# A change to a kernel

A Trainium2 kernel in Tile. Each change is traced through the code before it is run; then its result is given, and at the end why.

## The inputs

From the reference program:

~~~python
D_MODEL = 1024
BATCH = 1
SEQ = 512
DEPTH = 1
PLE_DIM = 256
D_FF = 4 * D_MODEL
EPS = 1e-6
RET_HEADS = 4
RET_DK = 128
RET_DV = 256
RET_CHUNK = 128
RET_QK = RET_HEADS * RET_DK
RET_V = RET_HEADS * RET_DV
ATT_PATTERNS = ((128, 1), (512, 4), (2048, 16))
N_GROUPS = len(ATT_PATTERNS)
ATT_HEADS = 4
ATT_HD = 128
ATT_W = ATT_HEADS * ATT_HD
ROPE_THETA = 10000.0
N_BRANCH = 2
IN_SIZES = (RET_QK, RET_QK, RET_V, RET_V,
            N_GROUPS * ATT_W, N_GROUPS * ATT_W, N_GROUPS * ATT_W,
            N_BRANCH * D_MODEL)
D_IN = int(sum(IN_SIZES))
IN_OFFSETS = tuple(int(o) for o in np.cumsum(IN_SIZES)[:-1])
kernel_name = "hybrid_gated_retention_dilated_attn_block"
_drawn_inputs = setup_inputs
def setup_inputs(seed: int = 0) -> dict:
    key = jax.random.key(seed)
    ks = jax.random.split(key, 20)
    f32 = jnp.float32
    def nrm(k, shape, scale):
        return jax.random.normal(k, shape, f32) * scale
    def gain(k, shape):
        return 1.0 + 0.02 * jax.random.normal(k, shape, f32)
    return {
        "x": nrm(ks[0], (BATCH, SEQ, D_MODEL), 1.0),
        "p": nrm(ks[1], (DEPTH, BATCH, SEQ, PLE_DIM), 1.0),
        "w_in": nrm(ks[2], (DEPTH, D_MODEL, D_IN), D_MODEL ** -0.5),
        "b_gate": nrm(ks[3], (DEPTH, N_BRANCH * D_MODEL), 0.01),
        "g_mix": gain(ks[4], (DEPTH, D_MODEL)),
        "q_gain": gain(ks[5], (DEPTH, N_GROUPS, ATT_HD)),
        "k_gain": gain(ks[6], (DEPTH, N_GROUPS, ATT_HD)),
        "ret_gn": gain(ks[7], (DEPTH, RET_V)),
        "w_ret_out": nrm(ks[8], (DEPTH, RET_V, D_MODEL), RET_V ** -0.5),
        "w_att_out": nrm(ks[9], (DEPTH, ATT_W, D_MODEL), ATT_W ** -0.5),
        "w_o": nrm(ks[10], (DEPTH, D_MODEL, D_MODEL), D_MODEL ** -0.5),
        "g_mlp": gain(ks[11], (DEPTH, D_MODEL)),
        "w_up": nrm(ks[12], (DEPTH, D_MODEL, D_FF), D_MODEL ** -0.5),
        "w_down": nrm(ks[13], (DEPTH, D_FF, D_MODEL), D_FF ** -0.5),
        "g_ple": gain(ks[14], (DEPTH, D_MODEL)),
        "w_ple_proj": nrm(ks[15], (DEPTH, PLE_DIM, D_MODEL), PLE_DIM ** -0.5),
        "w_ple_gate": nrm(ks[16], (DEPTH, D_MODEL, D_MODEL), D_MODEL ** -0.5),
    }
def setup_inputs(seed=0):
    import zlib
    import numpy as np
    out = dict(_drawn_inputs(seed))
    spreads = {}
    factors = {'b_gate': 28.29,
     'g_mix': 4.202,
     'q_gain': 39.781,
     'k_gain': 39.525,
     'ret_gn': 21.755,
     'g_mlp': 12.223,
     'g_ple': 200.0,
     'p': 8.0,
     'w_ple_proj': 8.0,
     'w_ple_gate': 8.0}
    for name, (base, spread) in spreads.items():
        noise = np.random.default_rng([zlib.crc32(name.encode()), seed]).standard_normal(out[name].shape)
        drawn = base * np.exp(spread * noise) if base else spread * noise
        out[name] = __import__('jax').numpy.asarray(drawn.astype(out[name].dtype))
    for name, factor in factors.items():
        out[name] = (out[name] * factor).astype(out[name].dtype)
    return out
~~~

## The kernel

This version passes the check below. Parts that the changes do not touch are left out, as marked.

~~~python
from contextlib import ExitStack
import numpy as np
import concourse.bacc as bacc
import concourse.bass as bass
import concourse.tile as tile
from concourse import mybir
from concourse.bass_utils import run_bass_kernel_spmd
from concourse.masks import make_identity
F32 = mybir.dt.float32
F32R = mybir.dt.float32r
AF = mybir.ActivationFunctionType
ALU = mybir.AluOpType
AX = mybir.AxisListType
P = 128
S = 512
D = 1024
NT = S // P
KD = D // P
DFF = 4 * D
NF = DFF // 512
H = 4
HD = 128
NG = 3
DIL = 4
# ... lines 25 to 28 left out
SEVEN = ((1, 0), (5, 0), (1, 1), (5, 1), (2, 0), (3, 0), (3, 1), (6, 0), (6, 1), (2, 1), (7, None), (4, None))
BANK = {1: "b", 2: "a", 3: "c", 4: "b", 5: "c", 6: "b", 7: "b"}
FACTOR = {1: "B11", 2: "B21", 3: "B22", 4: "T4", 5: "T1", 6: "T2", 7: "T3"}
HALVES = ((1, 0), (1, 1), (5, 0), (5, 1)) + SEVEN[4:]
LEFT = {1: 0, 2: 1, 4: 2, 7: 3, 5: 4, 6: 5, 3: 6}
RQ, RK, RV, RG = 0, 512, 1024, 2048
AQ, AK, AV = 3072, 4608, 6144
GR, GA = 7680, 8704
def shape_constants():
# ... lines 38 to 41 left out
    rope = np.power(10000.0, (-np.arange(0, HD, 2, dtype=f) / f(HD)).astype(np.float64)).astype(f)
    cst = np.zeros((2, S, 2, HD), f)
# ... lines 44 to 55 left out
    dec = np.zeros((P, P + 2 * NT * H), f)
    dec[:, :P] = i <= j
    for h in range(H):
        past = log_g[h] * (np.arange(NT)[None] * P + i + 1)
        dec[:, P + h : P + NT * H : H] = np.exp(-past) * HD ** -0.5
        dec[:, P + NT * H + h :: H] = EPS * np.exp(-2 * past)
    turned = np.ascontiguousarray(cst[1].transpose(1, 2, 0)).reshape(2 * HD, S)
    return {"c_rot": cst.reshape(2 * S, 2 * HD), "c_turn": turned, "c_mask": mask, "c_dec": dec}
def R(ap):
    return ap.bitcast(F32R)
class Block:
    def __init__(self, ctx, tc, a):
        self.tc, self.nc, self.a = tc, tc.nc, a
        pool = lambda n, b, **k: ctx.enter_context(tc.tile_pool(name=n, bufs=b, **k))
        self.const = pool("const", 1)
# ... lines 71 to 74 left out
        self.tabp = pool("tabp", 4)
# ... lines 76 to 78 left out
        self.dram = pool("dram", 1, space=bass.MemoryType.DRAM)
        self.n = 0
        self.ev = 0
        self.clock = 0
        self.queue = []
        self.done = set()
        self.pinned = False
        self.hook = None
        self.chained, self.added = {}, {}
        self.spare = False
        self.plan, self.raws, self.loaded, self.used = [], [], [], 0
# ... lines 90 to 95 stand in the diff
        if key is not None:
            self.done.add(key)
    def tick(self):
        self.clock += 1
        if self.clock % self.PACE:
            return
        for _ in range(self.PACE):
            i = next((i for i, (ready, _, _) in enumerate(self.queue) if ready <= self.clock), None)
            if i is None:
                return
            self.pop(i)
    def force(self, key):
        while key not in self.done:
            self.pop(0)
    def nm(self, s):
        self.n += 1
        return f"{s}{self.n}"
    def big(self, s="b"):
        return self.bigp.tile([P, 4, 512], F32, tag="big", name=self.nm(s))
    def tmp(self, s="t"):
        return self.tmpp.tile([P, 512], F32, tag="tmp", name=self.nm(s))
    def small(self, w, s="s"):
        return self.sm.tile([P, w], F32, tag=f"sm{w}", name=self.nm(s))
    def bank(self, s="pa"):
        return self.psa.tile([P, 512], F32, tag="psa", name=self.nm(s))
    def gbank(self, s="pg"):
        return self.psg.tile([P, 512], F32, tag="psg", name=self.nm(s))
    def evac(self, out, in_, scale=None):
        self.ev ^= 1
        if self.ev or self.spare:
            self.nc.scalar.activation(out, in_, AF.Copy, **({} if scale is None else {"scale": scale}))
        elif scale is not None:
            self.nc.vector.tensor_scalar(out, in_, scale, None, op0=ALU.mult)
        else:
            self.nc.vector.tensor_copy(out, in_)
    AHEAD = 2
    def plan_rows(self, w, c0, nk, r0=0, g0=None):
        for u in range(nk // 2):
            self.plan.append((w[r0 + 256 * u : r0 + 256 * (u + 1), c0 : c0 + 512], None if g0 is None else g0 + 2 * u))
    def plan_seven(self, w, r0, c1, c2, order, vector=()):
        cols = (c1, c2)
        q = lambda i, j, u: w[r0 + 512 * i + 256 * u : r0 + 512 * i + 256 * (u + 1), cols[j] : cols[j] + 512]
        n = len(self.plan)
        units = [(FACTOR[m], v) for m, u in order for v in ((0, 1) if u is None else (u,))]
        at = lambda name, u: n + units.index((name, u))
        for name, u in units:
            if name == "T1":
                src = q(0, 1, u) if name in vector else (q(0, 1, u), q(0, 0, u))
                if name in vector:
                    self.added[at("B11", u)] = at("T1", u), at("B11", u)
            elif name == "T4" and name in vector:
                self.added[max(at("B21", u), at("T2", u))] = at("T2", u), at("B21", u)
                src = (None, at("T2", u))
            elif name[0] == "B":
                src = q(int(name[1]) - 1, int(name[2]) - 1, u)
            else:
                prev, ij = {"T2": ("T1", (1, 1)), "T3": ("B22", (0, 1)), "T4": ("T2", (1, 0))}[name]
                k = at(prev, u)
                self.chained[k] = q(*ij, u)
                src = (None, k)
            self.plan.append((src, None))
    def plan_cols(self, w, c0, nk, g0=None):
        for u in range(nk // 4):
            self.plan.append((w[512 * u : 512 * (u + 1), c0 : c0 + 256], None if g0 is None else g0 + 4 * u))
    def fetch(self, n):
        while len(self.raws) < min(len(self.plan), n):
            src, g0 = self.plan[len(self.raws)]
            add = None
            if isinstance(src, tuple):
                src, add = src[0], src[1:]
# ... lines 166 to 214 left out
    def mm3(self, ps, sh, sl, mh, ml, first, last, more=False):
        t = self.nc.tensor
        t.matmul(ps, sh, mh, start=first, stop=False, skip_group_check=more)
        t.matmul(ps, sh, ml, start=False, stop=False, skip_group_check=more)
        t.matmul(ps, sl, mh, start=False, stop=last, skip_group_check=more)
    def rows_gemm(self, act, nk, consume, group=2, need=None, halves=False, bank=None):
        banks = [None] * NT
        nu = nk // 2
        for u0 in range(0, nu, group):
            us = self.units(min(group, nu - u0))
            for t in range(NT):
                if need is not None:
                    need(t, u0)
                if u0 == 0:
                    banks[t] = (bank or self.gbank)()
                cols = [slice(0, 512)] if not (halves and t == NT - 1) else [slice(0, 256), slice(256, 512)]
                for c in cols:
                    if c.start:
                        banks[t] = self.gbank()
                    for u, (wh, wl) in enumerate(us):
                        for k in range(2):
                            kk = 2 * (u0 + u) + k
                            sh, sl = self.stat(act, kk, t)
                            self.mm3(banks[t][:, c], sh, sl, wh[:, k, c], wl[:, k, c], kk == 0, kk == nk - 1)
                        if u0 + u < nu - 1:
                            self.tick()
                    if u0 + len(us) == nu:
                        if len(cols) > 1:
                            consume(t, banks[t], c)
                        else:
                            consume(t, banks[t])
                        self.tick()
# ... lines 247 to 271 left out
    def rstd(self, ss, w, count, eps=EPS):
# ... lines 273 to 276 left out
    def split_T(self, src, t, gcol, c, dst, bank=None):
# ... lines 278 to 312 left out
    def gain_T(self, x, t, h, dst, key, lag, bank=None):
        y = x[:, h * 512 : (h + 1) * 512]
        self.later(lag, lambda: self.split_T([y], t, None, 4 * h, dst, bank), (key, t, h))
    def turn(self, x, out, goff):
        ps = self.bank("pt")
        for k in range(4):
            self.nc.tensor.transpose(ps[:, k * P : (k + 1) * P], x[:, k * P : (k + 1) * P], self.ident)
        g = self.gcol[:, goff : goff + 4].unsqueeze(2).to_broadcast([P, 4, P])
        self.nc.vector.tensor_tensor(out, ps.rearrange("p (k t) -> p k t", k=4), g, op=ALU.mult)
# ... lines 322 to 336 left out
    def setup(self):
# ... lines 338 to 341 left out
        for u in range(KD // 2):
            src, _ = self.plan[u]
            raw = self.wraw.tile([P, 1024], F32, tag="raw", name=self.nm("raw")).rearrange("p (k n) -> p k n", k=2)
            for k in range(2):
                c = slice((2 * u + k) * P, (2 * u + k + 1) * P)
                first = u == 0 and k == 0
# ... lines 348 to 369 left out
        for _ in range(WARM):
# ... lines 371 to 373 left out
    def load_tables(self):
        nc, a = self.nc, self.a
        self.rot_c = self.big("rotc")
        rc = self.rot_c.rearrange("p (s u) (v e) -> p s (u v) e", s=2, v=2)
        self.rc = rc
# ... lines 379 to 391 left out
        self.hT = self.new_act(2, "h")
# ... lines 393 to 439 left out
        self.pT = [[self.tmp(n) for _ in range(2)] for n in ("ph", "plo")]
# ... lines 441 to 470 left out
        self.r_square, self.r_minus = self.r_more[:, 0], self.r_more[:, 1]
        nc.gpsimd.tensor_tensor(self.r_square, self.r, self.r, op=ALU.mult)
# ... lines 473 to 476 left out
        self.r_free = self.tabp.tile([P, S], F32, tag="tab", name="r_free")
        self.nc.sync.dma_start(self.r_free, self.r_dram.rearrange("t c -> c t").to_broadcast([P, S]))
    def rotate(self, zn, C, Sn, out=None):
        nc = self.nc
        t1, t2 = self.tmp("ro"), self.tmp("ro")
        o = self.tmp("ro") if out is None else out
        v4 = lambda ap: ap.rearrange("p (h e) -> p h e", h=H)
        bc = lambda ap, w: ap.unsqueeze(1).to_broadcast([P, H, w])
        nc.vector.tensor_tensor(v4(t1), v4(zn), bc(C, HD), op=ALU.mult)
        for half in range(2):
            o0, i0 = half * 64, 64 - half * 64
            nc.vector.tensor_tensor(v4(t2)[:, :, o0 : o0 + 64], v4(zn)[:, :, i0 : i0 + 64],
                                    bc(Sn[:, o0 : o0 + 64], 64), op=ALU.mult)
        nc.vector.tensor_tensor(o, t1, t2, op=ALU.add)
        return o
    def heads_T(self, rots, perm, lag):
        out = self.big("hT")
        def head(h):
            ps = self.bank("ph")
            for t in range(NT):
                self.nc.tensor.transpose(ps[:, t * P : (t + 1) * P], rots[t][:, h * HD : (h + 1) * HD], self.ident)
            if perm:
                self.evac(out[:, h].rearrange("p (r l) -> p r l", r=DIL), ps.rearrange("p (l r) -> p r l", r=DIL))
            else:
                self.evac(out[:, h], ps)
        for h in range(H):
            self.later(lag, lambda h=h: head(h))
        return out
    def tables(self, g, n):
        C = self.tabp.tile([P, NT, HD], F32, tag="tab", name=self.nm("C"))
        Sn = self.tabp.tile([P, NT, HD], F32, tag="tab", name=self.nm("S"))
        for o, part, gi in ((C, 0, 2 * n), (Sn, 1, 2 * n + 1)):
            ins = self.nc.vector.tensor_tensor(
                o, self.rc[:, 0, :, part * HD : (part + 1) * HD],
                self.gains[:, g, gi].unsqueeze(1).to_broadcast([P, NT, HD]), op=ALU.mult)
            self.tc.keep_in_program_order(ins)
        return C, Sn
    def att_proj(self, g, n):
# ... lines 515 to 518 left out
        if n == 0:
            self.rq = self.const.tile([P, NT, H], F32, name=f"rq{g}")
        def consume(t, ps):
            ss, v = self.small(H, "ss"), self.small(H, "v")
            r = self.rq[:, t] if n == 0 else self.small(H, "r")
            j = self.tmp("j")
            for h in range(H):
                c = slice(h * HD, (h + 1) * HD)
                nc.scalar.activation(j[:, c], ps[:, c], AF.Square, accum_out=ss[:, h : h + 1])
            C, Sn = tabs[0]
            rots.append(self.rotate(ps, C[:, t], Sn[:, t]))
            sums.append((ss, v, r))
            if n == 0 and g:
                factor(t)
            elif n:
                factor(t)
                if t:
                    scale(t - 1)
                if t == NT - 1:
                    scale(t)
            elif t == NT - 2:
                self.token_squares(0)
            elif t == NT - 1:
                self.token_squares(2)
                self.token_factors()
                for i in range(NT):
                    factor(i)
                self.ahead(4)
        def factor(t):
            ss, v, r = sums[t]
            if n == 0:
                nc.vector.tensor_scalar(v, ss, self.floor_q[:, t : t + 1], None, op0=ALU.add)
            else:
                nc.vector.tensor_scalar(v, ss, 1.0 / HD, self.floor[:, t : t + 1], op0=ALU.mult, op1=ALU.add)
            nc.gpsimd.tensor_tensor(r, v, self.mhalf[:, :H], op=ALU.pow)
        def scale(t):
            o = rots[t].rearrange("p (h e) -> p h e", h=H)
            nc.vector.tensor_tensor(o, o, sums[t][2].unsqueeze(2).to_broadcast([P, H, HD]), op=ALU.mult)
        if lazy:
            self.first_panel(consume, lambda: tabs.append(self.tables(g, n)))
        else:
            self.rows_gemm(self.hT, KD, consume)
        if n == 0 and g:
            self.strided_factors(g)
        return self.heads_T(rots, g > 0, 16 if lazy else 12)
    def strided_factors(self, g):
        d = self.dram.tile([S, H], F32, name=f"rq_dram{g}", tag=f"rq_dram{g}")
        src, self.rq = self.rq, self.const.tile([P, NT, H], F32, name=f"rqs{g}")
# ... lines 567 to 576 stand in the diff
        sv = s[:, : nh * w].rearrange("p (h e) -> p h e", h=nh)
        nc.vector.tensor_tensor(sv, sc[:, : nh * w].rearrange("p (h e) -> p h e", h=nh),
                                mask.unsqueeze(1).to_broadcast([P, nh, w]), op=ALU.add)
        mx = self.small(nh, "mx")
        nc.vector.tensor_reduce(mx, sv, axis=AX.X, op=ALU.max)
        nc.vector.scalar_tensor_tensor(m, mx, -1.0, r, op0=ALU.mult, op1=ALU.mult)
        if past is not None:
            nc.vector.tensor_tensor(m, m, past, op=ALU.min)
        for h in range(nh):
            c = slice(h * w, (h + 1) * w)
            nc.scalar.activation(e[:, c], s[:, c], AF.Exp, bias=m[:, h : h + 1], scale=r[:, h : h + 1],
                                 accum_out=l[:, h : h + 1])
        return e
    def transpose4(self, e, out=None):
        ps = self.bank("pe")
        for k in range(4):
            self.nc.tensor.transpose(ps[:, k * P : (k + 1) * P], e[:, k * P : (k + 1) * P], self.ident)
        pT = self.tmp("pT") if out is None else out
        self.evac(pT, ps)
        return pT
    def attention(self):
        nc = self.nc
# ... lines 599 to 650 stand in the diff
            es = []
            wide = g == 0 and r > 0
            if not wide:
                sc = self.bank("sc")
                for h in range(H):
                    nc.tensor.matmul(sc[:, h * P : (h + 1) * P], qT[:, h, rs], kT[:, h, rs], start=True, stop=True)
                es.append(self.softmax(sc, P, H, self.mask[:, 128 * (g + 1) : 128 * (g + 2)], rq[:, r], m, l,
                                       None if past is None else past[:, r, 0]))
                self.es[g, r] = es[0]
            else:
                for hp in range(2):
                    sc = self.bank("sc")
                    for h in range(2):
                        nc.tensor.matmul(sc[:, h * 256 : (h + 1) * 256], qT[:, 2 * hp + h, rs],
                                         kT[:, 2 * hp + h, (r - 1) * P : (r + 1) * P], start=True, stop=True)
# ... lines 666 to 687 stand in the diff
                self.oT.append(self.big("oT"))
            oT = self.oT[0]
            po = self.bank("po")
            wide = g == 0 and r > 0
            for h in range(H):
                if wide:
# ... lines 694 to 701 stand in the diff
            pv = po.rearrange("p (h i) -> p h i", h=H)
            if g > 0:
                rs = oT[:, :, r * P : (r + 1) * P]
                nc.vector.tensor_tensor(rs, rs, pv, op=ALU.add)
            else:
# ... lines 707 to 719 stand in the diff
            self.force(("sc", g, r))
        t3 = lambda s: self.sm.tile([P, NT, H], F32, tag="sm16", name=self.nm(s))
        f, l = t3("f"), st[:, :, 1]
        nc.vector.tensor_tensor(f, st[:, :, 0], past[:, :, 0], op=ALU.subtract)
        nc.scalar.activation(f, f, AF.Exp)
        w = t3("w")
        nc.vector.tensor_tensor(w, f, past[:, :, 1], op=ALU.mult)
        nc.vector.tensor_tensor(l, l, w, op=ALU.add)
        if g == NG - 1:
            inv = t3("inv")
            nc.vector.reciprocal(inv, l)
            nc.vector.tensor_tensor(f, f, inv, op=ALU.mult)
            for r in range(NT):
                e = self.es[g, r]
                for h in range(H):
                    c = slice(h * P, (h + 1) * P)
                    nc.scalar.activation(e[:, c], e[:, c], AF.Copy, scale=inv[:, r, h : h + 1])
        wide = self.const.tile([P, H * NT], F32, name=f"wide{g}")
# ... lines 738 to 740 left out
        def turn():
            ps = self.bank("pc")
            nc.tensor.transpose(ps[: H * NT, :P], wide, self.ident)
            turned = self.turned[: H * NT]
            nc.scalar.activation(turned, ps[: H * NT, :P], AF.Copy)
            nc.scalar.dma_start(d.rearrange("a (r l) -> (a r) l", r=DIL), turned)
        def load():
            spread.append(self.big("fb"))
            for h in range(H):
                nc.scalar.dma_start(spread[0][:, h], d[h : h + 1].to_broadcast([P, S]))
        def scale():
            for h in range(H):
                o = self.oT[0][:, h]
                nc.vector.tensor_tensor(o, o, spread[0][:, h], op=ALU.mult)
        self.later(1, turn)
        self.later(4, load)
        self.later(12, scale, ("scaled", g))
    def merged_split(self, O):
        nc = self.nc
        oh, ol = self.big("oh"), self.big("ol")
        nat = lambda ap: ap.rearrange("p (l r) -> p r l", r=DIL)
        def split(h):
            self.force(("att", 2, NT - 1))
            av = O[:, h].rearrange("p (r l) -> p r l", r=DIL)
            nc.scalar.activation(R(nat(oh[:, h])), av, AF.Copy)
            nc.vector.tensor_tensor(R(nat(ol[:, h])), av, nat(oh[:, h]), op=ALU.subtract)
        for h in range(H):
            self.later(2 + h, lambda h=h: split(h), ("split", h))
        return [oh], [ol]
    def token_factors_seven(self):
        nc = self.nc
        S = {m: self.big("us").rearrange("p (s k) (h t) -> p s (k h) t", s=2, h=2) for m in (5, 7, 6, 3)}
        def load(j):
            y = self.big("xc")
# ... lines 775 to 778 left out
        def make(j, y):
            for b in range(2):
                for i in range(2):
                    k = 2 * j + i + 4 * b
                    nc.scalar.activation(y[:, 2 * b + i], y[:, 2 * b + i], AF.Copy, scale=self.gcol[:, k : k + 1])
            a11, a21, a12, a22 = (y[:, 2 * b : 2 * b + 2, c : c + 256] for b in range(2) for c in (0, 256))
            v = {m: self.tmp("ds").rearrange("p (k t) -> p k t", k=2) for m in (5, 7, 6, 3)}
# ... lines 786 to 789 left out
            for m in (5, 7, 6, 3):
                hi, lo = (S[m][:, i, 2 * j : 2 * j + 2] for i in range(2))
                nc.scalar.activation(R(hi), v[m], AF.Copy)
                nc.vector.tensor_tensor(R(lo), v[m], hi, op=ALU.subtract)
        for j in range(2):
            def step(j=j):
                y = load(j)
                self.later(5, lambda: make(j, y), ("S", j))
            self.later(1 + 12 * j, step)
        def left(m, kk, p):
            if m in S:
                c = slice(p * P, (p + 1) * P)
                return R(S[m][:, 0, kk, c]), R(S[m][:, 1, kk, c])
            k, c = {1: (kk, 0), 2: (kk + 4, 0), 4: (kk + 4, 256)}[m]
            return tuple(R(part[k // 4][:, k % 4, c + p * P : c + (p + 1) * P]) for part in self.hT)
        def moving(m, kk):
            if m in S:
                return R(S[m][:, 0, kk]), R(S[m][:, 1, kk])
            k, c = {1: (kk, 0), 2: (kk + 4, 0), 4: (kk + 4, 256)}[m]
# ... lines 809 to 828 stand in the diff
        nc.sync.dma_start(tab, self.a["c_turn"].rearrange("(c p) t -> p c t", c=2))
        nc.vector.tensor_tensor(tab, tab, self.r_free.unsqueeze(1).to_broadcast([P, 2, S]), op=ALU.mult)
        held = []
        def consume(h, ps):
            if not held:
                held.append(self.big("qT"))
            out, t = held[0], self.tmp("ro")
            nc.vector.tensor_tensor(out[:, h], ps, tab[:, 0], op=ALU.mult)
            for o, i in ((0, 64), (64, 0)):
                nc.vector.tensor_tensor(t[o : o + 64], ps[i : i + 64], tab[o : o + 64, 1], op=ALU.mult)
            nc.vector.tensor_tensor(out[:, h], out[:, h], t, op=ALU.add)
# ... lines 840 to 855 stand in the diff
            def tile(n):
                if n not in tiles:
                    tiles[n] = self.big(n)
                return tiles[n]
            def after(m, p, ps):
                if m in (5, 1, 3):
                    held[m, p] = self.tmp(f"m{m}") if m != 5 else self.tabp.tile([P, 512], F32, tag="tab", name=self.nm("m5"))
                    nc.scalar.activation(held[m, p], ps, AF.Copy)
                elif m == 2:
                    nc.vector.tensor_tensor(tile("v")[:, p], held.pop((1, p)), ps, op=ALU.add)
                elif m == 4:
                    nc.scalar.activation(tile("v")[:, 2 + p], ps, AF.Copy)
                else:
                    t, x = {6: (p, 3), 7: (2 + p, 5)}[m]
                    g, r, s = tile("G")[:, t], self.r_minus[:, t : t + 1], self.tmp("sg")
                    nc.vector.tensor_tensor(g, held.pop((x, p)), ps, op=ALU.add)
                    nc.scalar.activation(s, g, AF.Sigmoid, scale=r)
                    nc.vector.scalar_tensor_tensor(g, g, r, s, op0=ALU.mult, op1=ALU.mult)
            self.seven_products(left, after)
            A.append(self.big("A"))
            for hh in range(2):
                self.ret_head(2 * pr + hh, (qT, kT, kd), tile("v"), tile("G"), inner, eps, A)
        return A
    def ret_head(self, h, qk, v, G, inner, eps, A):
        nc = self.nc
        qT, kT, kd = qk
        c = slice((h % 2) * 256, (h % 2) * 256 + 256)
        hs = slice(h * HD, (h + 1) * HD)
        sT, st = [], []
        def scores():
            sc = self.bank("rs")
            for n in range(NT):
                i = slice(n * P, (n + 1) * P)
                nc.tensor.matmul(sc[:, i], kT[:, h, i], qT[:, h, i], start=True, stop=True)
            t = self.tmp("rsT")
            v4 = lambda ap: ap.rearrange("p (n i) -> p n i", n=NT)
            nc.vector.tensor_tensor(v4(t), v4(sc), inner.unsqueeze(1).to_broadcast([P, NT, P]), op=ALU.mult)
            sT.append(t)
        def state(n):
            ps = self.bank("kv")[:, :256]
            nc.tensor.matmul(ps, kd[:, n, hs], v[:, n, c], start=True, stop=True)
            s = self.tmp("st")[:, :256]
            if n == 0:
                nc.scalar.activation(s, ps, AF.Copy)
            else:
                nc.vector.tensor_tensor(s, st[-1], ps, op=ALU.add)
            st.append(s)
        pair = {}
        def values(i):
            y = self.bank("ry")[:, :256]
            r = slice(i * P, (i + 1) * P)
            nc.tensor.matmul(y, sT[0][:, r], v[:, i, c], start=True, stop=i == 0)
            if i:
                nc.tensor.matmul(y, qT[:, h, r], st[i - 1], start=False, stop=True)
            n, m = i // 2, i % 2
            if not m:
                pair[n] = self.tmp("At"), self.small(2, "ss"), self.small(2, "v"), self.small(2, "r")
            At, ss = pair[n][:2]
            nc.scalar.activation(At[:, 256 * m : 256 * (m + 1)], y, AF.Copy)
            nc.scalar.activation(y, y, AF.Square, accum_out=ss[:, m : m + 1])
            if m:
                self.later(1, lambda: means(n))
        def means(n):
            _, ss, u, r = pair[n]
# ... lines 920 to 922 left out
        def scale(n):
# ... lines 924 to 928 left out
        def turn(n):
            At = pair.pop(n)[0]
            ps = self.bank("pt")
            for k in range(4):
                nc.tensor.transpose(ps[:, k * P : (k + 1) * P], At[:, k * P : (k + 1) * P], self.ident)
            pv = ps.rearrange("p (i k t) -> p k i t", i=2, k=2)
            for k in range(2):
                kk = 2 * h + k
                out = A[h // 2][:, kk % 4, 256 * n : 256 * (n + 1)].rearrange("p (i t) -> p i t", i=2)
                nc.scalar.activation(out, pv[:, k], AF.Copy, scale=self.gcol[:, 8 + kk : 9 + kk])
# ... lines 939 to 948 left out
    def gates(self, bo, sink, banks):
        nc = self.nc
        held = {}
        v = lambda ap: ap.rearrange("p (k t) -> p k t", k=2)
        def after(m, p, ps):
            if m in (1, 3, 5):
                held[m, p] = self.tmp("g") if m != 5 else self.tabp.tile([P, 512], F32, tag="tab", name=self.nm("g5"))
# ... lines 956 to 967 left out
    def mix(self, A):
# ... lines 969 to 999 left out
        U, held, loaded = [[None] * 4, [None] * 4], {}, {}
# ... lines 1001 to 1048 left out
    def seven_products(self, left, after, order=SEVEN, turned="", before={}):
# ... lines 1050 to 1052 left out
        for i, (m, half) in enumerate(order):
# ... lines 1054 to 1056 left out
            for p, u in [(p, u) for p in range(2) for u in ((0, 1) if half is None else (half,))]:
# ... lines 1058 to 1061 left out
                for n, k in [(n, k) for n in range(2 if turned else 1) for k in range(2)]:
                    first, last, more = u == 0 and n == 0 and k == 0 and b not in begun, u == 1 and k == 1, b in begun
# ... lines 1064 to 1073 left out
    def seven_gemm(self, left, xs, f, ready, order=SEVEN, before={}):
# ... lines 1075 to 1084 left out
        self.seven_products(left, after, order, before=before)
    def slots(self):
# ... lines 1087 to 1096 left out
    def up_products(self, h2):
        nc = self.nc
        U, split = self.slots()
        held, before = {}, {}
        v = lambda ap: ap.rearrange("p (k t) -> p k t", k=2)
        def after(m, p, ps):
            k = slice(2 * p, 2 * p + 2)
            if m in (1, 3, 5):
                held[m, p] = self.tmp("r") if m != 5 else self.tabp.tile([P, 512], F32, tag="tab", name=self.nm("r5"))
# ... lines 1106 to 1131 left out
    def tail(self, mx):
# ... lines 1133 to 1136 left out
        v2 = self.const.tile([P, NT], F32, name="v2")
# ... lines 1138 to 1145 left out
        every, turned = slice(0, 4), {}
# ... lines 1147 to 1159 left out
        def ready(t, j):
            def step():
                c = slice(P * (t % 2), P * (t % 2 + 1))
                self.turn(xs[t][:, 512 * j : 512 * (j + 1)], zq[t // 2][:, j, :, c], 40 + 4 * j)
                i = t // 2, j
                turned[i] = turned.get(i, 0) + 1
                if turned[i] == 2:
                    self.later(5 if i == (1, 1) else 0, lambda: quarter(*i), ("q", i))
            self.later(3, step)
            if (t, j) == (3, 0):
                self.embed_split()
        def mix_left(m, kk, p):
            c = slice(LEFT[m] * 256 + p * P, LEFT[m] * 256 + (p + 1) * P)
            return (R(mx[i][kk].rearrange("p a b -> p (a b)")[:, c]) for i in range(2))
        with self.tc.manual_schedule(engines={nc.scalar.engine, nc.vector.engine}):
            self.AHEAD = 3
            self.seven_gemm(mix_left, xs, one, ready)
            self.embed()
            for m in (3, 6, 4):
                if m == 3:
                    self.force(("q", (1, 1)))
                self.force(("h2", m))
        for t in range(NT):
            self.mean_squares(xs[t], 4 + 5 * t, lambda mean, t=t: (mean(v2[:, t : t + 1]), self.done.add(("v2", t))))
        h3 = None
        for f in range(NF // 2):
            U, before = self.up_products(h2)
            if f == 0:
                for t in range(NT):
                    self.force(("v2", t))
                nc.vector.reciprocal(f2[:, :NT], v2)
                nc.vector.tensor_scalar(f2[:, NT:], f2[:, :NT], -1.0, None, op0=ALU.mult)
            ready = None
            if f == NF // 2 - 1:
                h3 = self.new_act(2, "h3")
                halves = [0] * NT
                def ready(t, j):
                    self.gain_T(xs[t], t, j, h3, "h3", 3)
                    halves[t] += 1
                    if halves[t] == 2:
                        self.mean_squares(xs[t], 3, lambda mean: factor(t, mean))
# ... lines 1201 to 1209 left out
            self.seven_gemm(lambda m, kk, p: (R(U[m][:, 0, kk, c(p)]), R(U[m][:, 1, kk, c(p)])), xs, f2, ready, HALVES, before)
        pp = [self.big("pp") for _ in range(2)]
# ... lines 1212 to 1215 left out
        for half in range(2):
            def need(t, u0):
                self.force(("h3", t, 0 if u0 < 2 and half == 0 else 1))
            def fin(t, ps, i=slice(0, 512)):
                s, o = self.tmp("fs"), self.tmp("fo")
                c = slice(half * 512 + i.start, half * 512 + i.stop)
                nc.scalar.activation(s[:, i], ps[:, i], AF.Sigmoid, scale=r3[:, t : t + 1])
                nc.vector.tensor_tensor(o[:, i], s[:, i], pp[half][:, t, i], op=ALU.mult)
                nc.vector.tensor_tensor(s[:, i], o[:, i], xs[t][:, c], op=ALU.add)
                nc.sync.dma_start(out[t * P : (t + 1) * P, c], s[:, i])
            self.rows_gemm(h3, KD, fin, need=need, group=GG[half], halves=half == 1)
# ... lines 1227 to 1242 stand in the diff
        self.plan_seven(a["w_o"][0], 0, 512, 0, SEVEN)
        for half in range(2):
            self.plan_rows(a["w_ple_proj"][0], 512 * half, 2)
        for f in range(NF // 2):
            self.plan_seven(a["w_up"][0], 0, 1024 * f + 512, 1024 * f, HALVES, ("T1",))
            self.plan_seven(a["w_down"][0], 1024 * f, 512, 0, HALVES, ("T1",))
        for half in range(2):
            self.plan_rows(a["w_ple_gate"][0], 512 * half, KD, g0=32)
    def run(self):
        self.w_in = self.a["w_in"][0]
        self.make_plan()
# ... lines 1254 to 1261 stand in the diff
def kernel(**inputs):
    nc = bacc.Bacc("TRN2", target_bir_lowering=False, num_devices=1, dynamic_dma_scratch_size=4096)
    data = {n: np.ascontiguousarray(inputs[n]) for n in _INS}
    data.update(shape_constants())
    qk = []
    for n in ("q_gain", "k_gain"):
        g = inputs[n][0].reshape(NG, 2, HD // 2)
        qk += [g.reshape(NG, HD), g[:, ::-1].reshape(NG, HD)]
    data["rot_gains"] = np.ascontiguousarray(np.stack(qk, 1).reshape(1, -1))
    data["x_cols"] = np.ascontiguousarray(inputs["x"][0].T)
    data["p_cols"] = np.ascontiguousarray(inputs["p"][0, 0].T)
# ... lines 1273 to 1284 left out
~~~

## The check

Each version is built for the chip and then run in the instruction-level simulator with its race detector on. The run must end, and the outputs must be finite and agree with the reference within bounds. A version can fail by a data race, a semaphore race, a deadlock, NaN or inf, wrong values, a read of memory that it has not written, or a refusal by the build. The simulator fills memory that was never written with NaN and refuses most reads of bytes that still belong to an earlier tile. Tile gives a tile its slot at its first write; tiles of one tag take their slots in the order in which the code first writes them, while other ready work may be reordered; a deadlock over slots is found when the kernel is built. The race detector takes semaphore waits and drains, with what follows from them, as order. Queue order serves between TensorE's matmuls and transposes, except in the row-tile case below; on another engine it does not order a compute instruction's write after an earlier compute instruction's read, whatever the distance. It also counts as data races, when nothing orders them, two engines on one PSUM bank and 32-partition quadrant, reads included; two matmuls from different row tiles of one tiling mode into one bank and quadrant; and two Pool instructions in which different Q7 cores both read or both write the same 16 partitions, the cores being counted from each operand's start partition. A wait on an engine's compute instruction covers its earlier compute instructions. Most reads of SBUF or PSUM bytes last written under another tensor's name are refused, padding included.

## Change 1, to the kernel above

~~~diff
--- before.py
+++ after.py
@@ -90,6 +90,8 @@
     PACE = 2
     def later(self, lag, fn, key=None):
         self.queue.append((self.clock + lag, fn, key))
+    def prompt(self, lag, fn, key=None):
+        self.queue.insert(0, (self.clock + lag, fn, key))
     def pop(self, i):
         _, fn, key = self.queue.pop(i)
         fn()
@@ -567,10 +569,6 @@
         dst = self.rq.rearrange("p r h -> p (r h)")
         self.later(4, lambda: self.nc.scalar.dma_start(d.rearrange("(t p) h -> p t h", p=P), src))
         self.later(8, lambda: self.nc.scalar.dma_start(dst, d.rearrange("(l r) h -> l (r h)", r=DIL)))
-    def v_proj(self):
-        v = self.big("v")
-        self.rows_gemm(self.hT, KD, lambda t, ps: self.evac(v[:, t], ps, self.r[:, t : t + 1]))
-        return v
     def softmax(self, sc, w, nh, mask, r, m, l, past=None):
         nc = self.nc
         s, e = self.tmp("sm"), self.tmp("se")
@@ -599,52 +597,72 @@
         with self.tc.manual_schedule(engines={nc.scalar.engine, nc.vector.engine}):
             qk = self.att_proj(0, 0), self.att_proj(0, 1)
         nc.sync.dma_start(self.mask, self.a["c_mask"])
-        self.left = self.token_factors_seven()
-        v0 = self.v_proj()
         self.gain_rows(1, NG)
         self.rot_rows(1)
-        first = self.scores(0, *qk, None, v0, 2)
-        qk = [self.att_proj(1, 0)]
-        strided = self.to_strided(first)
-        qk.append(self.att_proj(1, 1))
-        pT = self.big("pT")
-        past = self.scores(1, *qk, strided, held=pT)
-        self.later(22, lambda: self.rescale(1, strided, past), ("past", 1))
-        v1, v2 = self.values_seven()
-        values = self.weigh_values(1, v1, pT)
+        self.spare = True
+        self.left = self.token_factors_seven()
+        rq = self.rq
+        qk1 = self.att_proj(1, 0), self.att_proj(1, 1)
+        pT = [self.big("pT") for _ in range(2)]
+        first, turned = self.scores(0, *qk, rq, None, pT)
+        strided = self.const.tile([P, NT, 2, H], F32, name="st0p")
+        self.prompt(10, lambda: self.to_strided(first, strided))
+        past, turned1 = self.scores(1, *qk1, self.rq, strided, None, 18)
+        self.later(24, lambda: self.rescale(1, strided, past), ("past", 1))
+        v0, v1 = self.values_seven((self.r, self.r_minus))
+        for g, v, pTs, lag in ((0, v0, turned, 2), (1, v1, turned1, 8)):
+            values = self.weigh_values(g, v, pTs)
+            for r in range(NT):
+                self.later(lag, lambda r=r, values=values: values(r), ("att", g, r))
+        qk = self.att_proj(2, 0), self.att_proj(2, 1)
+        last, turned = self.scores(2, *qk, self.rq, past, None, 14)
+        self.later(21, lambda: self.rescale(2, past, last), ("past", 2))
+        dec, kdec = self.decays()
+        kd, v2 = self.values_seven((None, self.r_minus), self.ret_keys(kdec))
+        values = self.weigh_values(2, v2, turned)
         for r in range(NT):
-            self.force(("pT", 1, r))
-            self.later(8, lambda r=r: values(r), ("att", 1, r))
-        qk = self.att_proj(2, 0), self.att_proj(2, 1)
-        self.spare = True
-        last = self.scores(2, *qk, past, v2)
-        self.later(21, lambda: self.rescale(2, past, last), ("past", 2))
-    def values_seven(self):
+            self.later(5, lambda r=r, values=values: values(r), ("att", 2, r))
+        return dec, kd
+    def values_seven(self, scale, ready=None):
         nc = self.nc
         for j in range(2):
             self.force(("S", j))
-        v, held = [self.big("v") for _ in range(2)], {}
+        held, out = {}, {}
+        def tile(n):
+            if n not in out:
+                out[n] = self.big("v")
+            return out[n]
         def after(m, p, ps):
             t = p if m in (1, 2, 3, 6) else 2 + p
-            r = (self.r if m in (1, 2, 4) else self.r_minus)[:, t : t + 1]
+            main = m in (1, 2, 4)
+            r = scale[0 if main else 1]
+            by = {} if r is None else dict(scale=r[:, t : t + 1])
+            if main:
+                o = tile(0)[:, t]
+            elif m in (3, 5):
+                o = self.tmp("m3") if m == 3 else self.tabp.tile([P, 512], F32, tag="tab", name=self.nm("m5"))
+                held[{3: 6, 5: 7}[m], p] = o
+            else:
+                o = held.pop((m, p))
             if m in (1, 3, 5, 4):
-                o = self.tmp(f"m{m}") if m != 5 else self.tabp.tile([P, 512], F32, tag="tab", name=self.nm("m5"))
-                nc.scalar.activation(o, ps, AF.Copy, scale=r)
-                held[m, p] = o
+                nc.scalar.activation(o, ps, AF.Copy, **by)
+            elif r is None:
+                nc.vector.tensor_tensor(o, o, ps, op=ALU.add)
             else:
-                o = held.pop(({2: 1, 6: 3, 7: 5}[m], p))
-                nc.vector.scalar_tensor_tensor(o, ps, r, o, op0=ALU.mult, op1=ALU.add)
-            if m in (2, 4, 6, 7):
-                dst = v[0 if m in (6, 7) else 1]
+                nc.vector.scalar_tensor_tensor(o, ps, r[:, t : t + 1], o, op0=ALU.mult, op1=ALU.add)
+            if m in (6, 7):
                 for q in range(DIL):
-                    nc.sync.dma_start(dst[32 * t : 32 * (t + 1), q], o[q : P : DIL])
+                    nc.sync.dma_start(tile(1)[32 * t : 32 * (t + 1), q], o[q : P : DIL])
+            if m in (2, 4) and ready is not None:
+                ready(t, o)
         self.seven_products(self.left, after)
-        return v
-    def scores(self, g, qT, kT, past, v=None, lag=14, held=None):
+        return tile(0), tile(1)
+    def scores(self, g, qT, kT, rq, past, held=None, lag=2):
         nc = self.nc
         st = self.const.tile([P, NT, 2, H], F32, name=f"st{g}")
-        pTs, rq = [[] for _ in range(NT)], self.rq
+        pTs = [[] for _ in range(NT)]
         self.es = {}
+        slots = None if held is None else [b[:, i] for b in held for i in range(4)]
         def block(r):
             m, l = st[:, r, 0], st[:, r, 1]
             rs = slice(r * P, (r + 1) * P)
@@ -666,22 +684,22 @@
                     hs = slice(2 * hp, 2 * hp + 2)
                     es.append(self.softmax(sc, 256, 2, self.mask[:, 0:256], rq[:, r, hs], m[:, hs], l[:, hs]))
             for e in es:
-                out = None if held is None else held[:, r]
-                self.later(8 if g < 2 else 11, lambda e=e: turn(e, r, out), ("pT", g, r))
-            if v is not None:
-                self.later(15 if g < 2 else 18, lambda: values(r), ("att", g, r))
-        def turn(e, r, out):
+                self.later((5, 8, 11)[g], lambda e=e: turn(e, r), ("pT", g, r))
+        def turn(e, r):
             if g == 2:
                 self.force(("past", 2))
+            if g == 1 and not self.pT1:
+                self.pT1.append(self.big("pT"))
+            out = slots.pop(0) if slots else self.pT1[0][:, r] if g == 1 else None
             pTs[r].append(self.transpose4(e, out))
-        if v is not None:
-            values = self.weigh_values(g, v, pTs)
         for r in range(NT):
             self.later(lag, lambda r=r: block(r), ("sc", g, r))
-        return st
+        return st, pTs
     def weigh_values(self, g, v, pTs):
         nc = self.nc
         def values(r):
+            while len(pTs[r]) < (2 if g == 0 and r > 0 else 1):
+                self.force(("pT", g, r))
             if g:
                 self.force(("scaled", g))
             if not self.oT:
@@ -694,8 +712,7 @@
                     blocks = [(r - 1 + b, pTs[r][h // 2][:, (2 * (h % 2) + b) * P : (2 * (h % 2) + b + 1) * P])
                               for b in range(2)]
                 else:
-                    pT = pTs[r][0] if isinstance(pTs, list) else pTs[:, r]
-                    blocks = [(r, pT[:, h * P : (h + 1) * P])]
+                    blocks = [(r, pTs[r][0][:, h * P : (h + 1) * P])]
                 for b, (vt, pt) in enumerate(blocks):
                     nc.tensor.matmul(po[:, h * P : (h + 1) * P], v[:, vt, h * HD : (h + 1) * HD], pt,
                                      start=b == 0, stop=b == len(blocks) - 1)
@@ -707,13 +724,13 @@
                 ov = oT.rearrange("p h (q a l) -> p h q a l", q=DIL, a=NT)
                 self.evac(ov[:, :, :, r], pv.rearrange("p h (l q) -> p h q l", q=DIL))
         return values
-    def to_strided(self, st):
-        nc = self.nc
+    def to_strided(self, st, out):
+        nc = self.nc
+        for r in range(NT):
+            self.force(("sc", 0, r))
         d = self.dram.tile([S, 2 * H], F32, name="st_dram", tag="st_dram")
-        nc.sync.dma_start(d.rearrange("(a u) c -> u a c", u=P), st.rearrange("p a k h -> p a (k h)"))
-        out = self.const.tile([P, NT, 2, H], F32, name="st0p")
-        nc.sync.dma_start(out.rearrange("p r k h -> p (r k h)"), d.rearrange("(l r) c -> l (r c)", r=DIL))
-        return out
+        nc.scalar.dma_start(d.rearrange("(a u) c -> u a c", u=P), st.rearrange("p a k h -> p a (k h)"))
+        self.prompt(3, lambda: nc.scalar.dma_start(out.rearrange("p r k h -> p (r k h)"), d.rearrange("(l r) c -> l (r c)", r=DIL)))
     def rescale(self, g, past, st):
         nc = self.nc
         for r in range(NT):
@@ -809,20 +826,22 @@
             return tuple(R(part[k // 4][:, k % 4, c : c + 256]) for part in self.hT)
         self.moving = moving
         return left
-    def ret_proj(self, scale):
-        nc = self.nc
-        held = []
-        def consume(t, ps):
-            if not held:
-                held.append(self.big("kd"))
-            kd = held[0]
+    def decays(self):
+        nc = self.nc
+        dec = self.tabp.tile([P, P + 2 * NT * H], F32, tag="tab", name="dec")
+        nc.sync.dma_start(dec, self.a["c_dec"])
+        kdec = dec[:, P : P + NT * H].rearrange("p (t h) -> p t h", t=NT)
+        nc.vector.tensor_tensor(kdec, kdec, self.r_square.unsqueeze(2).to_broadcast([P, NT, H]), op=ALU.mult)
+        return dec, kdec
+    def ret_keys(self, kdec):
+        nc = self.nc
+        def turn(t, k):
             z = self.tmp("rz")
             for h in range(H):
                 c = slice(h * HD, (h + 1) * HD)
-                nc.scalar.activation(z[:, c], ps[:, c], AF.Copy, scale=scale[:, t, h : h + 1])
-            self.rotate(z, self.rc[:, 1, t, :HD], self.rc[:, 1, t, HD:], kd[:, t])
-        self.rows_gemm(self.hT, KD, consume)
-        return self.heads_T([held[0][:, t] for t in range(NT)], False, 14), held[0]
+                nc.scalar.activation(z[:, c], k[:, c], AF.Copy, scale=kdec[:, t, h : h + 1])
+            self.rotate(z, self.rc[:, 1, t, :HD], self.rc[:, 1, t, HD:], k)
+        return lambda t, k: self.later(4, lambda: turn(t, k), ("kd", t))
     def ret_cols(self):
         nc = self.nc
         tab = self.rc[:, 0].rearrange("p u e -> p (u e)").rearrange("p (c t) -> p c t", c=2)
@@ -840,16 +859,14 @@
         for c in range(2):
             self.cols_gemm(self.hT, KD, lambda n, ps: consume(2 * c + n, ps))
         return held[0]
-    def retention(self, left):
-        nc = self.nc
-        dec = self.tabp.tile([P, P + 2 * NT * H], F32, tag="tab", name="dec")
-        nc.sync.dma_start(dec, self.a["c_dec"])
-        t3 = lambda ap: ap.rearrange("p (t h) -> p t h", t=NT)
-        inner, kdec, eps = dec[:, :P], t3(dec[:, P : P + NT * H]), t3(dec[:, P + NT * H :])
-        nc.vector.tensor_tensor(kdec, kdec, self.r_square.unsqueeze(2).to_broadcast([P, NT, H]), op=ALU.mult)
+    def retention(self, dec, kd):
+        nc, left = self.nc, self.left
+        inner, eps = dec[:, :P], dec[:, P + NT * H :].rearrange("p (t h) -> p t h", t=NT)
         self.spread_factors()
         qT = self.ret_cols()
-        kT, kd = self.ret_proj(kdec)
+        for t in range(NT):
+            self.force(("kd", t))
+        kT = self.heads_T([kd[:, t] for t in range(NT)], False, 6)
         A = []
         for pr in range(2):
             tiles, held = {}, {}
@@ -1227,16 +1244,14 @@
         order.__exit__(None, None, None)
     def make_plan(self):
         a, w = self.a, self.w_in
+        pairs = {1: (AV, AV + 512), 2: (RK, AV + 1024)}
         for g in range(NG):
             for c in (AQ, AK):
                 self.plan_rows(w, c + 512 * g, KD)
-            if g == 0:
-                self.plan_rows(w, AV, KD)
-            elif g == 1:
-                self.plan_seven(w, 0, AV + 1024, AV + 512, SEVEN, ("T1", "T4"))
+            if g:
+                self.plan_seven(w, 0, *pairs[g], SEVEN, ("T1",))
         for c in range(2):
             self.plan_cols(w, RQ + 256 * c, KD)
-        self.plan_rows(w, RK, KD)
         for c in (0, 512):
             self.plan_seven(w, 0, RV + c, RG + c, SEVEN, ("T1", "T4"))
         self.plan_mix()
@@ -1254,8 +1269,8 @@
         self.setup()
         self.oT = []
         self.turned = self.const.tile([P, P], F32, name="turned")
-        self.attention()
-        mx = self.mix(self.retention(self.left))
+        self.pT1 = []
+        mx = self.mix(self.retention(*self.attention()))
         self.tail(mx)
         assert self.used == len(self.plan) and not self.queue
 _INS = ["x", "w_in", "w_ret_out", "w_att_out", "w_o", "w_up", "w_down", "w_ple_proj", "w_ple_gate"]
~~~

### Trace

1. Hunks in order.
- `prompt` inserts a work item at queue index 0.
- `v_proj` is removed (one `big`).
- `attention`: `spare = True` comes earlier. Group 0's values move into a seven-product shared with group 1, and the retention keys share one with group 2. There are two held `pT` bigs, `st0p` is made by the caller, and lags change.
- `values_seven`: scale pair, one tile written in place, the other by strided DMA, plus a `ready` hook.
- `scores`: `rq` argument, `slots`, `self.pT1`, returns `st, pTs`.
- `weigh_values`: a while-force on `pTs`.
- `to_strided`: forces the scores, DMAs on the scalar queue.
- `decays`/`ret_keys` replace `ret_proj`; `retention` takes `dec, kd`.
- `make_plan`: new order and columns.
- `run`: `pT1 = []`, new call.

2. Does the weight plan match consumption? The plan is Q0, K0, Q1, K1, seven(AV, AV+512), Q2, K2, seven(RK, AV+1024), RQ columns, RV/RG sevens. The code runs `att_proj(0,*)`, `att_proj(1,*)`, `values_seven`, `att_proj(2,*)`, `values_seven`, `ret_cols`, retention sevens. Same order. `w_in` loses `"T4"` from `vector`, so T4 chains from T2: `self.chained[at("T2")] = q(1,0)`. `w_up` uses the same form with `("T1",)`, and `HALVES` has `SEVEN`'s tail. The fetch body is left out.

3. Algebra of `values_seven`. m=1 writes `tile(0)[:, p]`, m=2 adds to it, m=4 writes `tile(0)[:, 2+p]`; these are column c1. m=3 is stored under `held[6,p]`, m=5 under `held[7,p]`; m=6 and m=7 pop those keys, and their result is column c2. Retention gives c1 to `v` and c2 to `G` with `r_minus`, so the sign is right. First call: c1=AV is natural-order group 0 scaled by `r`; c2=AV+512 is DMAed in strided order for group 1. Second call: c1=RK has scale None, a plain copy for m=1,4 and `tensor_tensor` add for m=2; c2=AV+1024 is strided with `r_minus`. Each operation has one PSUM tensor input, which is legal on VectorE, and matches the old use otherwise.

4. Keys. `ready(t, o)` fires at m=2 (t=0,1) and m=4 (t=2,3), so every t once. `turn` writes `z = k*kdec`, then `rotate(z, ..., k)` overwrites `k`, after the four copies that read it; the whole group is traced under one tile, so Tile orders it. `kdec` comes from the DMA into `dec` then an in-place multiply with `r_square`, which `token_factors` made earlier. `rc[:, 1]` is read here; `ret_cols` overwrites only `rc[:, 0]`, whose last reader `tables(2,1)` is already traced. `retention` forces `("kd", t)` for all t before `heads_T`.

5. `pTs` counts for group 0: r=0 gives 1, r=1..3 give 2 each, 7 in all; `slots` has 8. Question: can the `while len(pTs[r]) < 2: self.force(...)` spin for ever, since the first of two turns already marks the key? It needs `values(r)` to run before the second turn. Block items have lag 2, turns lag 5, so all turns are out by about clock 14. Values are queued only after the whole seven-product. `seven_products`' tick lines are left out; `rows_gemm` ticks once per six matmuls, and at that rate the 28 (p,u) pairs give about 28 ticks. The turns also lie ahead in the queue. No spin on that count.

6. `to_strided` sits at index 0 with lag 10; it forces `("sc", 0, r)`, then prompts the read DMA at index 0 with lag 3. Clock 0 being the call, `st0p` is written by about 14, and the scores of group 1 start at 18. Any force pops index 0 first, so the writer is always traced before the readers. The DRAM tile orders store and load. `rq` for group 0 is saved before `att_proj(1,0)` replaces `self.rq`; group 1 gets `rqs1`, group 2 `rqs2`. The `self.es = {}` reset drops nothing that is needed: only `es[2, r]` is read, in `rescale`.

7. Does `rescale(1)`'s `scale` touch `self.oT[0]` before group 0's values made it? `rescale` pops at 24 and its `scale` has lag 12, so 36. `values_seven` ends near 28, the group 0 values are ready at 30 and drain two per two ticks: 30, 30, 32, 32. Thus oT is complete before 36, with a margin of a couple of pops. No force lies between: `values_seven` forces only `("S", j)` at its start, and S was made during 32 ticks of projection. Group 1's values at 36 force `("scaled", 1)`, which by then is behind no group 0 item. It holds if the tick count is near 28.

8. Group 2: blocks at 14 or later, `rescale` at 21, turns at block+11 forcing `("past", 2)`, its `scale` at about 33, values at 28+5=33 forcing `("scaled", 2)`. Group 1's values (about 36 after the earlier clock) are finished within the 32 ticks of `att_proj(2,*)`. `merged_split` forces `("att", 2, 3)`. Order kept.

9. `tab` has 4 slots. At the second seven: `dec` 1 plus m5 twice = 3; C and Sn of group 2 were last read by traced rotates. In retention: `dec`, `r_free`, m5 twice = 4, as previously.

10. `tmp`: around tick 14 of the second seven, 4 rots plus 2 m3; at 16 to 20, 4 es, one sm and m3; at 24 to 32, 3 to 4 of es/pT plus rz, ro, ro, about 7. The projections themselves already need around 10 (q rots still held, k rots, j, t1, t2). No growth visible; the pool size is left out.

11. Retention, unchanged, at the second pair holds hT 4, S 4, oT 1, qT/kT/kd 3, A 1, v and G 2 = 15, plus a new v while the old pair's heads linger, about 16. The pool size is left out, so the risk stays open but is comparable with the passing peak.

12. PSUM use: `spare` puts plain evacuations on ScalarE; each bank tile is still traced. The moved products use the same banks map. GpSimd gets no PSUM operand.

13. Weighing: no certain fault in the printed lines. The riskiest new access is `scale` on `self.oT[0]` against group 0's late values, closed by lag 24+12 against 28+2; next is the `big` demand of about 16, a possible build deadlock. The forecast is that the version passes.

Verdict before the run: it passes the check (chance of passing: 72 in 100).

### Result

The version passed the check. It also gave the right result on a Trainium2 chip.

## Why change 1 passed

A near version read memory that it had not written, or went out of bounds:

~~~text
RuntimeError: Attempt to read data for sbuf tensor st0p_1122 (id: 218) accessed memory that's uninitialized
~~~

From that version to this one:

~~~diff
--- before.py
+++ after.py
@@ -91,4 +91,6 @@
     def later(self, lag, fn, key=None):
         self.queue.append((self.clock + lag, fn, key))
+    def prompt(self, lag, fn, key=None):
+        self.queue.insert(0, (self.clock + lag, fn, key))
     def pop(self, i):
         _, fn, key = self.queue.pop(i)
@@ -605,5 +607,5 @@
         first, turned = self.scores(0, *qk, rq, None, pT)
         strided = self.const.tile([P, NT, 2, H], F32, name="st0p")
-        self.later(10, lambda: self.to_strided(first, strided))
+        self.prompt(10, lambda: self.to_strided(first, strided))
         past, turned1 = self.scores(1, *qk1, self.rq, strided, None, 18)
         self.later(24, lambda: self.rescale(1, strided, past), ("past", 1))
@@ -729,5 +731,5 @@
         d = self.dram.tile([S, 2 * H], F32, name="st_dram", tag="st_dram")
         nc.scalar.dma_start(d.rearrange("(a u) c -> u a c", u=P), st.rearrange("p a k h -> p a (k h)"))
-        self.later(3, lambda: nc.scalar.dma_start(out.rearrange("p r k h -> p (r k h)"), d.rearrange("(l r) c -> l (r c)", r=DIL)))
+        self.prompt(3, lambda: nc.scalar.dma_start(out.rearrange("p r k h -> p (r k h)"), d.rearrange("(l r) c -> l (r c)", r=DIL)))
     def rescale(self, g, past, st):
         nc = self.nc
~~~

The weakest place is `st0p`, read by group 1's blocks through `past[:, r, 0]`. Tile orders a read only after writes already traced, so the load must be popped from the Python queue first. This rule comes from the queue code and Tile's tracing.

`tick` takes the first ready item, two every second tick. Count from the scores call, even clock assumed. Group 0's blocks pop at 2 and 4. Their seven turns join behind group 1's blocks, which were queued with lag 18.

In the near version `to_strided` pops at 10 and `self.later(3, ...)` puts the load behind those turns. Three turns are out by 10, and heads take 12 and 14. Two more turns go at 16, leaving two ahead of the load. At 18 and 20 the group 1 blocks, earlier in the queue, pop first. They read `st0p` before its only write was traced, hence "accessed memory that's uninitialized". The message names the tensor; the reader is likely the `op=ALU.min` with `past`.

Here `self.queue.insert(0, ...)` in `prompt` makes the load first in line. It is ready at 13 and pops at 14, before 18. A force after `to_strided` also pops it first. The forces of `("sc", 0, r)` ensure that group 0's statistics were traced before they are stored.

The trace in hindsight. Step 6 decided it: load at about 14, blocks at 18, index 0 popped first.

Step 2's "`w_in` loses `"T4"`" is too broad: only the attention seven drops it, and the RV/RG sevens keep `("T1", "T4")`. The plan order is unaffected.

Step 5, "all turns are out by about clock 14", is false. Heads and group 1 blocks lie ahead, so the seventh turn pops at 24, assuming an even starting clock. Queue order still puts it before the values.

Step 7, "30, 30, 32, 32", is false on its own 28-tick assumption. The rescale's `turn` and `load` take 30, so the values take 32, 32, 34, 34, still before `scale` at 36.

The 28 ticks rest on left-out lines of `seven_products`. Steps 10 and 11 left the pool sizes open; the pass settles that the build found no slot deadlock.

To carry over. When a deferred queue traces both a load and its readers, simulate the queue position as well as the lag: a smaller lag does not help an item appended behind others if its readers already stand ahead of it and other ready items ahead of it take the pops until those readers are ready.
